# A change to a kernel

A Trainium2 kernel in raw Bass. Each change is traced through the code before it is run; then its result is given, and at the end why.

## The inputs

From the reference program:

~~~python
D_MODEL = 1024
BATCH = 1
SEQ = 1024
DEPTH = 1
DEC_BATCH = 8
DEC_SEQ = 4
PAST_LEN = 4096
PAGE_SIZE = 128
D_MIX = D_MODEL
HG_WIDTH = D_MIX // 2
HG_HEADS = 4
HG_DK = HG_WIDTH // HG_HEADS
HG_DV = HG_DK
HG_CHUNK = 64
NSA_WIDTH = D_MIX - HG_WIDTH
NSA_HEADS = 8
NSA_DK = NSA_WIDTH // NSA_HEADS
NSA_KV_HEADS = 2
NSA_GROUP = NSA_HEADS // NSA_KV_HEADS
CMP_STRIDE = 16
CMP_BLOCK = 32
CMP_PARTS = CMP_BLOCK // CMP_STRIDE
CMP_HIDDEN = 4 * NSA_DK
SLC_BLOCK = 64
SLC_TOPK = 16
WINDOW = 512
WIN_QBLOCK = 128
SLC_QBLOCK = 16
N_KV_SLOTS = 4
D_FF = 2816
CONV_W = 3
EPS = 1e-6
COL_KV = N_KV_SLOTS * NSA_KV_HEADS * NSA_DK
COL_WIN = 2 * NSA_KV_HEADS * NSA_DK
COL_GATE = 3 * NSA_HEADS
SPLITS = (HG_WIDTH, HG_WIDTH, HG_WIDTH, HG_WIDTH, NSA_WIDTH, COL_KV, COL_WIN, COL_GATE)
D_IN = 4 * HG_WIDTH + NSA_WIDTH + COL_KV + COL_WIN + COL_GATE
kernel_name = "hgrn2_nsa_convffn_hybrid_step"
_drawn_inputs = setup_inputs
def setup_inputs(seed: int = 0) -> dict:
    key = jax.random.key(seed)
    ks = jax.random.split(key, 24)
    f32 = jnp.float32
    nrm = lambda k, shape, scale=1.0: scale * jax.random.normal(k, shape, f32)
    n_pages = PAST_LEN // PAGE_SIZE
    n_used = DEC_BATCH * n_pages
    n_pool = n_used + n_used // 4
    win_len = min(WINDOW, PAST_LEN)
    page_table = jax.random.permutation(ks[3], n_pool)[:n_used].reshape(DEC_BATCH, n_pages).astype(jnp.int32)
    return {
        "x_prompt": nrm(ks[0], (BATCH, SEQ, D_MODEL)),
        "x_sample": nrm(ks[1], (DEC_BATCH, DEC_SEQ, D_MODEL)),
        "cache_nsa_kv": nrm(ks[2], (DEPTH, n_pool, PAGE_SIZE, N_KV_SLOTS, NSA_KV_HEADS, NSA_DK)),
        "cache_win_kv": nrm(ks[4], (DEPTH, DEC_BATCH, win_len, 2, NSA_KV_HEADS, NSA_DK)),
        "state_hgrn": nrm(ks[5], (DEPTH, DEC_BATCH, HG_HEADS, HG_DK, HG_DV), 0.3),
        "state_ffn_conv": nrm(ks[6], (DEPTH, DEC_BATCH, CONV_W - 1, D_FF)),
        "page_table": page_table,
        "norm1": 1.0 + nrm(ks[7], (DEPTH, D_MODEL), 0.05),
        "w_in": nrm(ks[8], (DEPTH, D_MODEL, D_IN), D_MODEL ** -0.5),
        "hg_lb_logits": nrm(ks[9], (DEPTH + 1, HG_WIDTH)),
        "hg_norm": 1.0 + nrm(ks[10], (DEPTH, HG_WIDTH), 0.05),
        "cmp_pe": nrm(ks[11], (DEPTH, 2, CMP_PARTS, CMP_STRIDE, NSA_DK), 0.5),
        "cmp_w1": nrm(ks[12], (DEPTH, 2, CMP_PARTS, CMP_STRIDE, NSA_DK, CMP_HIDDEN), (CMP_BLOCK * NSA_DK) ** -0.5),
        "cmp_w2": nrm(ks[13], (DEPTH, 2, CMP_HIDDEN, NSA_DK), CMP_HIDDEN ** -0.5),
        "w_out": nrm(ks[14], (DEPTH, D_MIX, D_MODEL), D_MIX ** -0.5),
        "norm2": 1.0 + nrm(ks[15], (DEPTH, D_MODEL), 0.05),
        "w_gate": nrm(ks[16], (DEPTH, D_MODEL, D_FF), D_MODEL ** -0.5),
        "w_val": nrm(ks[17], (DEPTH, D_MODEL, D_FF), D_MODEL ** -0.5),
        "conv_w": nrm(ks[18], (DEPTH, CONV_W, D_FF), CONV_W ** -0.5),
        "conv_b": nrm(ks[19], (DEPTH, D_FF), 0.02),
        "w_down": nrm(ks[20], (DEPTH, D_FF, D_MODEL), D_FF ** -0.5),
        "norm_f": 1.0 + nrm(ks[21], (D_MODEL,), 0.05),
    }
def setup_inputs(seed=0):
    import zlib
    import numpy as np
    out = dict(_drawn_inputs(seed))
    spreads = {}
    factors = {'conv_b': 5.743}
    for name, (base, spread) in spreads.items():
        noise = np.random.default_rng([zlib.crc32(name.encode()), seed]).standard_normal(out[name].shape)
        drawn = base * np.exp(spread * noise) if base else spread * noise
        out[name] = jnp.asarray(drawn.astype(out[name].dtype))
    for name, factor in factors.items():
        out[name] = (out[name] * factor).astype(out[name].dtype)
    return out
~~~

## The kernel

This version passes the check below. Parts that the changes do not touch are left out, as marked.

~~~python
from contextlib import ExitStack
import concourse.bass as bass
from concourse import mybir
F32 = mybir.dt.float32
F32R = mybir.dt.float32r
I32 = mybir.dt.int32
U32 = mybir.dt.uint32
ALU = mybir.AluOpType
ACT = mybir.ActivationFunctionType
AX = mybir.AxisListType
P = 128
D = 1024
KD = D // P
# ... lines 14 to 39 left out
class Steps:
    def __init__(self, eng, sem, base=0):
        self.eng, self.sem, self.base, self.n = eng, sem, base, 0
    def __call__(self, ins):
        self.n += 1
        ins.then_inc(self.sem, 1)
        self.eng.wait_ge(self.sem, self.base + self.n)
# ... lines 47 to 52 left out
    at = np.arange(P + DT)
# ... lines 54 to 75 left out
def project_in(nc, io, keep, scratch, consts_sb):
# ... lines 77 to 83 left out
    LW = D_IN - 6 * HGW
# ... lines 85 to 98 left out
    with ExitStack() as ctx:
        sb = lambda name, shape, dt=F32: ctx.enter_context(nc.sbuf_tensor(name, shape, dt))
        sem = lambda name: counted(ctx.enter_context(nc.semaphore(name)), consts_sb["used"][1])
        with ExitStack() as place:
# ... lines 103 to 122 left out
        raw = sb("raw1", [P, KD, LW])
# ... lines 124 to 149 left out
        def evacuate(eng, u, kind, g, a, n0, nw, copy, gate=None, lows=None):
            eng.wait_ge(unit_ready, u + 1)
# ... lines 152 to 155 left out
            elif kind == "fm":
# ... lines 157 to 159 left out
            else:
                j = u - first_tm
                if j >= 4:
                    eng.wait_ge(stored[j % 4], 16 * (j // 4))
                r = rows(a)
                if stacked(u):
                    lows(copy(stage[0:r, j % 4, 0:nw], b[0:r, 0:nw]))
# ... lines 167 to 169 left out
        def evacuated(eng, u):
            for v in (u - 1, u):
                eng.wait_ge(kept[on_act[v]], nth[v])
        def high_part(j):
# ... lines 174 to 177 left out
            nc.scalar.copy(wH[:, j % 2, :, 0:w], raw[:, :, 0:w]).then_inc(wH_ready, 1)
        def rest(j):
            w = GROUPS[j][1]
            nc.vector.wait_ge(wH_ready, j + 1)
            nc.vector.tensor_tensor(wL[:, j % 2, :, 0:w], raw[:, :, 0:w], wH[:, j % 2, :, 0:w].bitcast(F32), ALU.subtract
# ... lines 183 to 223 left out
        def _(pool):
            for j, (c, w) in enumerate(GROUPS):
                if j >= 1:
                    pool.wait_ge(wL_ready, j)
                pool.dma_start(raw[:, :, 0:w], io["w_in"][0].rearrange("(k p) n -> p k n", p=P)[:, :, c:c + w]).then_inc(w_in_s, 16)
# ... lines 229 to 308 left out
        def _(dve):
# ... lines 310 to 366 left out
            lows = Steps(dve, low_added)
# ... lines 368 to 383 left out
            for u, (kind, g, a, n0, nw) in enumerate(units):
# ... lines 385 to 390 left out
                if not on_act[u]:
                    evacuate(dve, u, kind, g, a, n0, nw, lambda o, i: nc.vector.tensor_copy(o, i), lows=lows)
# ... lines 393 to 446 left out
def prompt_attention(nc, io, keep, scratch, consts_sb):
# ... lines 448 to 460 left out
        for kind, qt in [(CMP, 0)] + [(kind, qt) for qt in range(NQ) for kind in (SLC, WND)]:
# ... lines 462 to 498 left out
    with ExitStack() as ctx:
        sb = lambda name, shape, dt=F32: ctx.enter_context(nc.sbuf_tensor("a4_" + name, shape, dt))
        sem = lambda name: ctx.enter_context(nc.semaphore("p4_" + name))
# ... lines 502 to 527 left out
        t_ready, h_ready, l_ready, pv_ready = (sem(n) for n in ("t_ready", "h_ready", "l_ready", "pv_ready"))
# ... lines 529 to 533 left out
        def fill_released(eng, f):
            u = fill_unit[f]
            b = f - u.fill0
            if u.kind == CMP:
                eng.wait_ge(cs_ready, u.fills * u.g + b + 1)
            else:
                eng.wait_ge(e_ready, u.head0 + (b + 1) * u.per)
# ... lines 541 to 601 left out
        def _(act):
# ... lines 603 to 606 left out
            def second_high(i):
# ... lines 608 to 610 left out
                elif i in (2, 3):
# ... lines 612 to 614 left out
            def probabilities(u, b):
# ... lines 616 to 621 left out
                if b == 0 and u.dense >= 4:
                    v = dense[u.dense - 4]
                    act.wait_ge(t_ready, v.group0 + len(v.blocks))
# ... lines 625 to 628 left out
            def high_of(u, k):
                G = u.group0 + k
                act.wait_ge(t_ready, G + 1)
                src = pt[G % 3][:].rearrange("p b c -> p (b c)")
                if u.pair and k == u.groups - 1:
                    if u.qt + u.g > 0:
                        act.wait_ge(pv_ready, pv_before[u.n - 2 if u.qt else u.n - 3])
                    nc.scalar.copy(PcH[:], src).then_inc(h_ready, 1)
                else:
                    if G >= 3:
                        act.wait_ge(pv_ready, pv_of_group[G - 3])
                    nc.scalar.copy(PTH[:, G % 3, :], src).then_inc(h_ready, 1)
# ... lines 641 to 669 left out
        def _(dve):
# ... lines 671 to 676 left out
            def second_low(i):
# ... lines 678 to 682 left out
                elif i in (2, 3):
# ... lines 684 to 688 left out
            def maximum(u, b):
# ... lines 690 to 702 left out
                elif u.per == 2:
# ... lines 704 to 722 left out
            def rest_of(u, k):
                G = u.group0 + k
                dve.wait_ge(h_ready, G + 1)
                src = pt[G % 3][:].rearrange("p b c -> p (b c)")
                hi, lo = (PcH[:], PcL[:]) if u.pair and k == u.groups - 1 else (PTH[:, G % 3, :], PTL[:, G % 3, :])
                nc.vector.tensor_tensor(lo, src, hi.bitcast(F32), ALU.subtract).then_inc(l_ready, 1)
# ... lines 729 to 756 left out
        def _(pe):
# ... lines 758 to 790 left out
            def turn(u, k):
                G = u.group0 + k
                if G >= 3:
                    pe.wait_ge(l_ready, G - 2)
                elif G == 0:
# ... lines 796 to 807 left out
                last.then_inc(t_ready, 1)
            def values(u, k):
# ... lines 810 to 812 left out
                pe.wait_ge(l_ready, G + 1)
# ... lines 814 to 851 left out
def project_out(nc, io, keep, scratch, consts_sb):
    ident, hf = consts_sb["ident"], keep["hf"]
    with ExitStack() as ctx:
        sb = lambda name, shape: ctx.enter_context(nc.sbuf_tensor("a5_" + name, shape, F32))
        sem = lambda name: ctx.enter_context(nc.semaphore("p5_" + name))
# ... lines 857 to 865 left out
        py = [ctx.enter_context(nc.psum_tensor(f"py{i}", [P, 512], F32)) for i in range(4)]
# ... lines 867 to 877 left out
        first_w = lambda i: keep["raw"][:, 4 * i:4 * i + 4, 0:P]
# ... lines 879 to 890 left out
        def arrived(eng, t):
            if t < FRONT:
                eng.wait_ge(soft[f"p5_front_in{t}"], 48)
            else:
                eng.wait_ge(o_in[ring(t)], 48 * ((t - FRONT) // 3 + 1) - (16 if t == NT - 1 else 0))
        @block.sync
        def _(sp):
# ... lines 898 to 915 left out
            for h in range(2):
                sp.dma_start(keep["raw"][:, :, P * h:P * h + P], io["w_gate"][0].rearrange("(k p) n -> p k n", p=P)[:, :, FF // 2 * h:FF // 2 * h + P]
# ... lines 918 to 1002 left out
        def _(dve):
# ... lines 1004 to 1036 left out
            lows = Steps(dve, low_added)
# ... lines 1038 to 1042 left out
            for t in range(NT):
# ... lines 1044 to 1054 left out
                for h in range(2):
# ... lines 1056 to 1060 left out
                    if t == NT - 1:
                        lows(nc.vector.tensor_tensor(xt, xt, py[2 * (t % 2) + h][r:2 * r, :], ALU.add))
# ... lines 1063 to 1133 left out
def feed_forward(nc, io, keep, scratch, consts_sb):
# ... lines 1135 to 1202 left out
    with ExitStack() as ctx:
        sb = lambda name, shape, dt=F32: ctx.enter_context(nc.sbuf_tensor("a6_" + name, shape, dt))
        sem = lambda name: ctx.enter_context(nc.semaphore("p6_" + name))
# ... lines 1206 to 1208 left out
        with ExitStack() as views:
# ... lines 1210 to 1213 left out
            with ExitStack() as same:
# ... lines 1215 to 1221 left out
        S = sb("S", [P, 2, 4, P])
        mt = sb("mt", [P, 2, 3, 2, HW])
        raw = [keep["raw"], keep["raw1"]]
# ... lines 1225 to 1250 left out
        (nf_in, sum_ready, ms_ready, root_ready, root_step, scaled, out_ready, act_out, t_out) = (sem(n) for n in (
            "nf_in", "sum_ready", "ms_ready", "root_ready", "root_step", "scaled", "out_ready", "act_out", "t_out"))
# ... lines 1253 to 1270 left out
        def part_of_w(q, r):
            k, side = {M1: (0, 0), M2: (1, 0), M4: (1, 1), M7: (0, 1), M3: (1, 0)}[r]
            return raw[q % 2][:, 4 * k:4 * k + 4, P * side:P * side + P]
# ... lines 1274 to 1288 left out
        def released(eng, n):
            u, g = n // NGR, n % NGR
            if g < NGR - 1:
                eng.wait_ge(g_used, (NGR - 1) * u + g + 1)
            else:
                eng.wait_ge(d_ready, 4 * u + 4)
# ... lines 1295 to 1300 left out
        def _(sp):
            w_up = [io[w][0].rearrange("(k p) n -> p k n", p=P) for w in ("w_gate", "w_val")]
            def raw_in(q):
# ... lines 1304 to 1308 left out
                for h in range(2):
                    col = FF // 2 * h + P * i
                    sp.dma_start(raw[q % 2][:, :, P * h:P * h + P], w_up[q % 2][:, :, col:col + P]).then_inc(wu_in[q % 2], 16)
# ... lines 1312 to 1338 left out
            def acts_in(n):
# ... lines 1340 to 1342 left out
                elif n >= 3:
# ... lines 1344 to 1385 left out
            for t in range(5):
# ... lines 1387 to 1391 left out
                elif t0 < T:
# ... lines 1393 to 1445 left out
        def _(act):
# ... lines 1447 to 1459 left out
            def split(items):
                for what, *x in items:
                    (high_of_w if what == "w" else high_of_b)(*x)
# ... lines 1463 to 1481 left out
            def high_w(n):
# ... lines 1483 to 1485 left out
                elif n == STEPS - 1:
# ... lines 1487 to 1530 left out
            split(head_act[None])
            for x in order:
# ... lines 1533 to 1535 left out
                split(ahead(x, head_act))
# ... lines 1537 to 1584 left out
        def _(dve):
# ... lines 1586 to 1615 left out
            def split(items):
                for what, *x in items:
                    {"w": low_of_w, "b": low_of_b, "less": block_difference, "third": third_sum, "fourth": fourth_sum,
                     "sums": weight_sums}[what](*x)
# ... lines 1620 to 1675 left out
            def down_sum(n):
# ... lines 1677 to 1684 left out
                elif u == 4:
# ... lines 1686 to 1688 left out
                elif u == 5:
# ... lines 1690 to 1733 left out
            def means(step, a, b, squared):
                dve.wait_ge(ss_ready, squared)
                nc.vector.tensor_reduce(ms[:, a:b], ss[:, a:b, :], AX.X, ALU.add).then_inc(sum_ready, 1)
                dve.wait_ge(sum_ready, step)
# ... lines 1738 to 1756 left out
            split(head_dve[None])
            for x in order:
# ... lines 1759 to 1761 left out
                split(ahead(x, head_dve))
# ... lines 1763 to 1826 left out
        def _(pe):
# ... lines 1828 to 1886 left out
            def bank_free(u, o):
                if u == 0:
                    pe.wait_ge(*((kept, kept_at[LAST - 1, M4, 1]) if o == 0 else (added, len(by_dve))))
                elif u <= 2:
# ... lines 1891 to 1895 left out
            for n in range(6 * NGR):
                u, g = n // NGR, n % NGR
                operands(n)
                for o in range(4):
# ... lines 1900 to 1904 left out
                    elif o == 3:
# ... lines 1906 to 1948 left out
def select(nc, io, keep, scratch, consts_sb):
    ident = consts_sb["ident"]
    z = scratch["z_tok"]
    NS = 8
# ... lines 1953 to 1955 left out
    with ExitStack() as ctx:
        sb = lambda name, shape, dt=F32: ctx.enter_context(nc.sbuf_tensor("a5_" + name, shape, dt))
        sem = lambda name: counted(ctx.enter_context(nc.semaphore("p7_" + name)), consts_sb["used"][7])
# ... lines 1959 to 2304 left out
        def _(pe):
# ... lines 2306 to 2395 left out
            def turn_keys(e):
                if e == 0:
                    pe.wait_ge(a_kv_in, 64)
                elif e >= 2:
# ... lines 2400 to 2422 left out
            ready(0)
            values(0, 0)
            small_scores(1)
            values(0, 1)
            window_turn(0)
            choose(1)
            values(0, 2)
            importance(1)
            side_values(0)
            expand(1)
            values(0, 3)
            turn(1)
            ready(1)
            turn_keys(0)
            turn_keys(1)
            values(1, 0)
            turn_keys(2)
            turn_keys(3)
            values(1, 1)
            pe.wait_ge(kL_ready, 4)
            window(1)
            window_score(1)
            values(1, 2)
            window_turn(1)
            values(1, 3)
            side_values(1)
def compress_and_scan(nc, io, keep, scratch, consts_sb):
    ident = consts_sb["ident"]
    kcT_p, vc_p = keep["kcT_p"], keep["vc_p"]
    z = scratch["z_tok"]
    NS = 8
    NU = DB + 1
    SLOTS = 4
    NC = T // P
    NH1 = NC + 1
    NN = HH * NH1
    NL = len(HALVES)
    with ExitStack() as ctx:
        sb = lambda name, shape, dt=F32: ctx.enter_context(nc.sbuf_tensor("a3_" + name, shape, dt))
        sem = lambda name: counted(ctx.enter_context(nc.semaphore("p3_" + name)), consts_sb["used"][3])
        X, XP = keep["X"], keep["XP"]
        sb("X_room", [P, 4, 2, 2, 512]), sb("behind_X", [P, 16])
        sb("w1L_room", W1_SHAPE, F32R), sb("w1H_room", W1_SHAPE, F32R), sb("ws_room", [P, 8, 2, 256], F32R)
        w1, w1L, w1H, ws = keep["w1"], keep["w1L"], keep["w1H"], keep["ws"]
        SPLIT = 6
        XH, XL = (sb(n, [P, 2, 2, 512], F32R) for n in ("XH", "XL"))
        sb("behind_XL", [P, 32])
        KTH, KTL = (sb(n, [P, 512], F32R) for n in ("KTH", "KTL"))
        SH, SL = (sb(n, [P, 2, 256], F32R) for n in ("SH", "SL"))
        qpS, qpH = (sb(n, [P, 2, 5 * 32], F32R) for n in ("qpS", "qpH"))
        hs = sb("hs", [P, 2, 2, NG, 256])
        w2 = sb("w2", [P, 2, 2, DK])
        bias = sb("bias", [P, 4])
# ... lines 2476 to 2482 stand in the diff
        qblk = keep["qblk"]
        q_raw = sb("q_raw", [P, R, DT])
        sx, sxl = sb("sx", [64, 2, 512]), sb("sxl", [64, 512])
        kvc = sb("kvc", [P, 512])
        akq = sb("akq", [P, 4, 3, P])
        vin = sb("vin", [P, 4, P])
        gin = sb("gin", [P, 4, P])
        W = sb("W", [P, 2, NL, P])
        EA, QA, KE = (sb(n, [P, 2, P]) for n in ("EA", "QA", "KE"))
        QAm = sb("QAm", [P, DB, DT])
        KEt = sb("KEt", [P, 2, P])
        hmask = sb("hmask", [P, 6, 32])
        prod = sb("prod", [P, 6, 32])
        attT = sb("attT", [P, 2, P])
        attTd = sb("attTd", [DT, DT])
        KEtd = sb("KEtd", [DT, P])
        vsel = sb("vsel", [DT, DB, P])
        S = sb("S", [P, 2, P])
        S0 = sb("S0", [P, DB, P])
        ob = sb("ob", [P, 3, P])
        osq = sb("osq", [P, P])
        rowsel = sb("rowsel", [DT, DB])
        tokb = sb("tokb", [P, DB, DT])
        normw = sb("normw", [P, HGW])
        pt = ctx.enter_context(nc.psum_tensor("cpt", [P, 512], F32))
        hg = ctx.enter_context(nc.psum_tensor("chg", [P, 512], F32))
        taps = [ctx.enter_context(nc.psum_tensor(f"ctaps{m}", [P, 512], F32)) for m in range(2)]
        joint = ctx.enter_context(nc.psum_tensor("cjoint", [P, 512], F32))
        plain = [ctx.enter_context(nc.psum_tensor(f"cplain{m}", [P, 512], F32)) for m in range(2)]
        st = ctx.enter_context(nc.psum_tensor("cst", [P, 512], F32))
        w_in, q_in = sem("w_in"), sem("q_in")
        x_in = [consts_sb["soft"][f"p3_x_in{i}"] for i in range(SLOTS)]
# ... lines 2515 to 2521 stand in the diff
        s_ready, s_kept, c_ready, c_kept = (sem(n) for n in ("s_ready", "s_kept", "c_ready", "c_kept"))
        hs_ready = [sem("hs_ready0"), sem("hs_ready1")]
        s_added = sem("s_added")
        s_out2 = [sem("s_out20"), sem("s_out21")]
        qa_step = sem("qa_step")
        rows_kept, rows_turned = sem("rows_kept"), sem("rows_turned")
        c_out = sem("c_out")
        v_out = [sem(f"v_out{i}") for i in range(SLOTS)]
        xp_in = [sem(f"xp_in{i}") for i in range(4)]
        sx_in0, sx_in1 = (consts_sb["soft"][f"p7_sx_in{i}"] for i in range(2))
        hc_in, copies_out, s_out, s0_in, s0_out = (sem(n) for n in ("hc_in", "copies_out", "s_out", "s0_in", "s0_out"))
        hg_in = [sem(f"hg_in{i}") for i in range(4)]
        o_out = [sem(f"o_out{i}") for i in range(3)]
        sub_ready, exp_ready, w_ready, a_done, post_step, a_kept = (sem(n) for n in (
            "sub_ready", "exp_ready", "w_ready", "a_done", "post_step", "a_kept"))
        b_done, o_kept, s_ready2, sq_ready, sc_step, o_ready, vs_ready = (sem(n) for n in (
            "b_done", "o_kept", "s_ready2", "sq_ready", "sc_step", "o_ready", "vs_ready"))
        d_done, d_kept = sem("d_done"), sem("d_kept")
        block = ctx.enter_context(nc.Block())
        cache = io["cache_nsa_kv"][0].rearrange("n (c t) s g d -> (n c) (t s g d)", t=2)
        LAST = NS * NU
        PAIRS = NS * DB
        NSC = PAIRS // 2
        def split(at, g, a):
            s4 = pt[:].rearrange("p (h a n) -> p h a n", h=2, a=2)[DK * g:DK * g + DK]
            return s4[:, :, a, :] if at < PAIRS else s4[:, 0, a, 0:NCP]
        def part_of(x, at, g, a):
            if at >= PAIRS:
                return x[DK * a:DK * a + DK, NCP * g:NCP * g + NCP]
            return x[DK * a:DK * a + DK, :].rearrange("p (h g n) -> p h g n", h=2, g=NG)[:, :, g, :]
        parts = [(g, a) for g in range(NG) for a in range(2)]
        def unit(n):
            h, k = n // NH1, n % NH1
            return h, k, (DT if k == NC else P), (T if k == NC else k * P)
        def halves(x, h):
            return x.rearrange("p (b t) -> p b t", t=2 * h)
        def levels(n):
            return [(l, half) for l, half in enumerate(HALVES) if unit(n)[1] < NC or 2 * half <= DS]
        def decode(n):
            return unit(n)[1] == NC
        def turn_free(eng, at, kind):
            if kind == 0 and 1 <= at <= PAIRS:
# ... lines 2564 to 2575 stand in the diff
            eng.wait_ge(v_out[j % SLOTS], 16 * (j // SLOTS + 1))
        def states(n):
            return sum(unit(i)[1] < NC for i in range(n + 1))
        @block.gpsimd
        def _(pool):
            def differences(n):
                h, k, r, _ = unit(n)
                pool.wait_ge(hg_in[n % 4], 48 * (n // 4 + 1))
                if n >= 2:
                    pool.wait_ge(a_done, n - 1)
                a = akq[:, n % 4, 0, 0:r]
                for l, half in levels(n):
                    x, w = halves(a, half), halves(W[:, n % 2, l, 0:r], half)
                    mid = x[:, :, half - 1:half].to_broadcast([P, r // (2 * half), half])
                    nc.gpsimd.tensor_tensor(w[:, :, 0:half], mid, x[:, :, 0:half], ALU.subtract)
                    nc.gpsimd.tensor_tensor(w[:, :, half:], x[:, :, half:], mid, ALU.subtract)
                e = DS if decode(n) else P
                x = a.rearrange("p (b t) -> p b t", t=e)
                nc.gpsimd.tensor_tensor(KE[:, n % 2, 0:r].rearrange("p (b t) -> p b t", t=e), x[:, :, e - 1:e].to_broadcast([P, r // e, e]), x,
                                        ALU.subtract).then_inc(sub_ready, 1)
                if decode(n):
                    if h >= 1:
                        pool.wait_ge(d_done, 2 * h)
                    nc.gpsimd.tensor_tensor(vsel[:], vin[0:DT, n % 4].unsqueeze(1).to_broadcast([DT, DB, P]),
                                            rowsel[:].unsqueeze(2).to_broadcast([DT, DB, P]), ALU.mult).then_inc(vs_ready, 1)
            def scaled(n):
                h, k, r, _ = unit(n)
                g, o = gin[0:r, n % 4], ob[0:r, n % 3]
                pool.wait_ge(sq_ready, n + 1)
                step = Steps(pool, sc_step, n)
                step(nc.gpsimd.tensor_tensor(g, g, normw[0:r, h * P:(h + 1) * P], ALU.mult))
                nc.gpsimd.tensor_tensor(o, o, g, ALU.mult).then_inc(o_ready, 1)
            def gather(j):
                if j == SLOTS - 1:
                    pool.wait_ge(ws_ready, 2)
                else:
                    slot_free(pool, j - SLOTS)
                for half in range(2):
                    i = 8 * half + j % NS
                    nc.gpsimd.indirect_dma_start(X[:, j % SLOTS, half].rearrange("p t n -> p (t n)"), None, cache,
                                                 bass.IndirectOffsetOnAxis(ap=idx[:, j // NS, i:i + 1], axis=0)).then_inc(x_in[j % SLOTS], 16)
            def add_scores(n):
                pool.wait_ge(s_kept, n + 1)
                nc.gpsimd.tensor_tensor(sx[:, n % 2, :], sx[:, n % 2, :], sxl[:], ALU.add).then_inc(s_added, 1)
            differences(0)
            differences(1)
            pool.wait_ge(hc_in, 64)
            for at in range(LAST):
                if at + 3 < PAIRS:
                    gather(at + 3)
                if at % 2 == 0:
                    if at >= 2:
                        scaled(at // 2 - 1)
                    if 2 <= at <= PAIRS:
                        add_scores(at // 2 - 1)
                elif (at + 3) // 2 < NN:
# ... lines 2632 to 2634 left out
        def _(sp):
# ... lines 2636 to 2650 left out
            def states_out(n):
# ... lines 2652 to 2655 left out
                elif decode(n):
# ... lines 2657 to 2663 left out
            def prompt_rows(s):
                sp.wait_ge(mm_ready[0], PAIRS - NS + s + 1)
# ... lines 2666 to 2668 left out
            def first_scores():
                for j in (PAIRS - 4, PAIRS - 3):
# ... lines 2671 to 2676 left out
            def second_scores():
                for j in (PAIRS - 2, PAIRS - 1):
# ... lines 2679 to 2684 left out
            def third_values():
                sp.wait_ge(mm_ready[1], PAIRS + 4)
                for i in range(SLOTS):
                    sp.wait_ge(v_out[i], 16 * (PAIRS // SLOTS))
                sp.dma_start(keep["room2"][:], scratch["v_s"][0, 2]).then_inc(consts_sb["soft"]["p7_v_in2"], 16)
            def first_values(c):
                sp.wait_ge(mm_ready[1], (PAIRS + 6, LAST)[c])
                sp.dma_start(keep["V7"][c][:], scratch["v_s"][0, c]).then_inc(consts_sb["soft"][f"p7_v_in{c}"], 16)
            def first_blocks():
                sp.wait_ge(s_ready, PAIRS)
# ... lines 2695 to 2718 left out
            for at in range(LAST):
# ... lines 2720 to 2726 left out
                if at + 1 < PAIRS:
                    values(at + 1)
                if PAIRS - NS < at <= PAIRS:
                    prompt_rows(at - PAIRS + NS - 1)
                if at == PAIRS + 1:
                    first_scores()
                    first_blocks()
                if at == PAIRS + 2:
                    second_scores()
                if at == PAIRS + 6:
                    third_values()
                if at == PAIRS + 7:
# ... lines 2739 to 2741 left out
                if at % 2 == 0 and at >= 2:
# ... lines 2743 to 2749 left out
                    if at <= PAIRS:
# ... lines 2751 to 2757 left out
            for i in range(SLOTS):
                sp.wait_ge(v_out[i], 16 * (PAIRS // SLOTS))
# ... lines 2760 to 2765 left out
        def _(act):
            flat = lambda x, s: x[:, s].rearrange("p k q h -> p (k q h)")
            def exponentials(n):
                r = unit(n)[2]
                act.wait_ge(sub_ready, n + 1)
                if n >= 2:
                    act.wait_ge(o_kept, n - 1)
                    act.wait_ge(s_ready2, states(n - 2))
                    if decode(n - 2):
                        act.wait_ge(d_kept, 2 * ((n - 2) // NH1) + 2)
                ls = levels(n)
                w = W[:, n % 2, ls[0][0]:NL, 0:r]
                nc.scalar.activation(w, w, ACT.Exp)
                nc.scalar.activation(EA[:, n % 2, 0:r], akq[:, n % 4, 0, 0:r], ACT.Exp)
                nc.scalar.activation(KE[:, n % 2, 0:r], KE[:, n % 2, 0:r], ACT.Exp).then_inc(exp_ready, 1)
            def squares(n):
                r = unit(n)[2]
                act.wait_ge(o_kept, n + 1)
                nc.scalar.activation(osq[0:r], ob[0:r, n % 3], ACT.Square, accum_out=keep["hg_ss"][0:r, n % NH1, n // NH1:n // NH1 + 1]).then_inc(sq_ready, 1)
            def keep_taps(u):
                act.wait_ge(mm_ready[0], NS * u + NS)
                if u >= 1:
                    act.wait_ge(c_ready, 2 * (u - 1) + 1)
                for m in range(2):
                    nc.scalar.copy(hs[:, 0, m].rearrange("p g n -> p (g n)"), taps[m][:]).then_inc(taps_kept, 1)
            def prompt_hidden_rows(k):
                act.wait_ge(mm_ready[k], LAST)
                nc.scalar.copy(prow[:, k, :], (taps, plain)[k][0][:, 0:256]).then_inc(rows_kept, 1)
            def hidden(u, k):
                if u == 0:
                    act.wait_ge(bias_kept, 1)
                if k == 0:
                    act.wait_ge(even_ready, 2 * u + 2)
                else:
                    act.wait_ge(mm_ready[1], NS * u + NS)
                    if u >= 1:
                        act.wait_ge(c_ready, 2 * (u - 1) + 2)
                for m in range(2):
                    x = hs[:, k, m].rearrange("p g n -> p (g n)")
                    last = nc.scalar.activation(x, x if k == 0 else plain[m][:], ACT.Silu, bias=bias[:, 2 * k + m:2 * k + m + 1])
                last.then_inc(hs_ready[k], 1)
            def hidden_prompt(k):
                act.wait_ge(rows_turned, k + 1)
                for m in range(2):
                    last = nc.scalar.activation(hs[:, k, m, :, 0:NCP], (taps, plain)[k][1][:, P * m:P * m + P].rearrange("p (g n) -> p g n", g=NG),
                                                ACT.Silu, bias=bias[:, 2 * k + m:2 * k + m + 1])
                last.then_inc(hs_ready[k], 1)
            def keep_scores(n):
                act.wait_ge(s_ready, 2 * (n + 1))
                if n >= 1:
                    act.wait_ge(s_added, n)
                if n >= 2:
# ... lines 2818 to 2839 stand in the diff
                last.then_inc(h_ready[k], 1)
            def high_sum(at):
                act.wait_ge(sum_ready, at + 1)
                nc.scalar.copy(SH[:, at % 2, :], raw[:, 0:256]).then_inc(sumH_ready, 1)
            def keys_high(at):
                act.wait_ge(t_ready[2], at + 1)
                if at >= 1:
                    act.wait_ge(s_ready, at)
# ... lines 2848 to 2868 stand in the diff
            keys_high(0)
            nc.scalar.copy(ws[:, 1:NS, 0, :], keep["wsum"][:, 1:NS, :]).then_inc(wsH_ready, 1)
            exponentials(0)
            for at in range(LAST):
                u, s = at // NS, at % NS
                if at % 2 == 0 and 2 <= at <= PAIRS:
                    keep_scores(at // 2 - 1)
                high_parts(at + 1, (lambda: keep_taps(u)) if s == NS - 1 and u < DB else None)
                if s == NS - 1:
                    for k in range(2):
                        if u < DB:
                            hidden(u, k)
                        else:
                            prompt_hidden_rows(k)
                if at % 2 == 0 and at // 2 + 1 < NN:
                    exponentials(at // 2 + 1)
                if at % 2 == 1:
                    squares(at // 2)
            for k in range(2):
                hidden_prompt(k)
        @block.vector
        def _(dve):
            forget(dve, consts_sb["used"][1])
            flat = lambda x, s: x[:, s].rearrange("p k q h -> p (k q h)")
            def weigh(n):
                r = unit(n)[2]
                k, q = akq[:, n % 4, 2, 0:r], akq[:, n % 4, 1, 0:r]
                dve.wait_ge(exp_ready, n + 1)
                for l, half in levels(n):
                    w = halves(W[:, n % 2, l, 0:r], half)
                    nc.vector.tensor_tensor(w[:, :, 0:half], w[:, :, 0:half], halves(k, half)[:, :, 0:half], ALU.mult)
                    nc.vector.tensor_tensor(w[:, :, half:], w[:, :, half:], halves(q, half)[:, :, half:], ALU.mult)
                nc.vector.tensor_tensor(KE[:, n % 2, 0:r], KE[:, n % 2, 0:r], k, ALU.mult)
                last = nc.vector.tensor_tensor(QA[:, n % 2, 0:r], EA[:, n % 2, 0:r], q, ALU.mult)
                if decode(n):
                    last.then_inc(qa_step, 1)
                    dve.wait_ge(qa_step, n // NH1 + 1)
                    last = nc.vector.tensor_tensor(QAm[:], QA[:, n % 2, 0:r].unsqueeze(1).to_broadcast([P, DB, DT]), tokb[:], ALU.mult)
                last.then_inc(w_ready, 1)
            posts = Steps(dve, post_step)
            def pairs(n):
                dve.wait_ge(a_done, n + 1)
                if decode(n):
                    nc.vector.tensor_copy(KEtd[:], hg[0:DT, P:2 * P])
                    posts(nc.vector.tensor_tensor(prod[0:DT, 0:3, :], hg[0:DT, 0:96].rearrange("p (l t) -> p l t", l=3), hmask[0:DT, 3:6, :], ALU.mult))
                    nc.vector.tensor_reduce(attTd[:], prod[0:DT, 0:3, :].rearrange("p l t -> p t l"), AX.X, ALU.add).then_inc(a_kept, 1)
                    return
                t = attT[:, n % 2, :]
                posts(nc.vector.tensor_tensor(prod[:], hg[:, 0:192].rearrange("p (l t) -> p l t", l=6), hmask[:], ALU.mult))
                nc.vector.tensor_copy(t[0:64, 64:P], hg[0:64, 192 + 64:192 + P])
                for b in range(2):
                    nc.vector.tensor_copy(t[64 * b:64 * b + 32, 64 * b + 32:64 * b + 64], hg[64 * b:64 * b + 32, 192 + 64 * b + 32:192 + 64 * b + 64])
                nc.vector.tensor_copy(KEt[:, n % 2, :], hg[:, 320:448])
                for b in range(4):
                    r = slice(32 * b, 32 * b + 32)
                    last = nc.vector.tensor_reduce(t[r, r], prod[r].rearrange("p l t -> p t l"), AX.X, ALU.add)
                last.then_inc(a_kept, 1)
            def results(n):
                h, k, r, _ = unit(n)
                dve.wait_ge(b_done, n + 1)
                if n >= 3:
                    dve.wait_ge(o_out[n % 3], 16 * (n // 3))
                at = 256 if decode(n) else 0
                nc.vector.tensor_copy(ob[0:r, n % 3], hg[0:r, at:at + P]).then_inc(o_kept, 1)
                if k == 0:
                    if h >= 2:
                        dve.wait_ge(s_out, 16 * (h - 1))
                    nc.vector.tensor_copy(S[:, h % 2, :], hg[:, P:2 * P]).then_inc(s_ready2, 1)
                elif k < NC:
                    s = S[:, h % 2, :]
                    nc.vector.scalar_tensor_tensor(s, s, EA[:, n % 2, P - 1:P], hg[:, P:2 * P], ALU.mult, ALU.add).then_inc(s_ready2, 1)
            def decoded(n, half):
                h = n // NH1
                dve.wait_ge(d_done, 2 * h + half + 1)
                for b in range(4 * half, 4 * half + 4):
                    last = nc.vector.scalar_tensor_tensor(S0[:, b, :], S0[:, b, :], EA[:, n % 2, DS * b + DS - 1:DS * b + DS],
                                                          hg[:, P * (b % 4):P * (b % 4) + P], ALU.mult, ALU.add)
                last.then_inc(d_kept, 1)
            def keep_blocks(u):
                dve.wait_ge(c_ready, 2 * u + 2)
                if u == DB:
                    nc.vector.tensor_scalar(kcT_p[:], st[0:DK, 0:P].rearrange("p (g n) -> p g n", g=NG)[:, :, 0:NCP - 1], SCALE, None, ALU.mult)
                    nc.vector.tensor_copy(vc_p[0:NCP - 1].rearrange("p g d -> p (g d)"), st[0:NCP - 1, 256:384]).then_inc(c_kept, 1)
                    return
                if u >= 1:
                    dve.wait_ge(c_out, 16 * u)
                nc.vector.tensor_copy(kvc[:], st[:]).then_inc(c_kept, 1)
# ... lines 2956 to 2968 stand in the diff
                nc.vector.tensor_tensor(SL[:, at % 2, :], raw[:, 0:256], SH[:, at % 2, :].bitcast(F32), ALU.subtract).then_inc(l_ready[0], 1)
            def keys(at):
                dve.wait_ge(kh_ready, at + 1)
                nc.vector.tensor_tensor(KTL[:], pt[:], KTH[:].bitcast(F32), ALU.subtract).then_inc(kt_ready, 1)
            def low_taps(s, n):
                dve.wait_ge(wsH_ready, n)
                nc.vector.tensor_tensor(ws[:, s, 1, :], keep["wsum"][:, s, :], ws[:, s, 0, :].bitcast(F32), ALU.subtract).then_inc(ws_ready, 1)
            def join_taps(u):
                for m in range(2):
                    dve.wait_ge(taps_kept, 2 * u + m + 1)
                    dve.wait_ge(even_ready, 2 * u + m)
                    x = hs[:, 0, m]
                    boths(nc.vector.tensor_tensor(both[:], x[:, :, 0:P], x[:, :, P:2 * P], ALU.add))
                    boths(nc.vector.tensor_tensor(x[:, :, P:2 * P - 1], x[:, :, 0:P - 1], x[:, :, P + 1:2 * P], ALU.add))
                    nc.vector.tensor_tensor(x[:, :, 0:P], joint[:, 256 * m:256 * m + 256].rearrange("p (g n) -> p g n", g=NG), both[:], ALU.subtract
                                            ).then_inc(even_ready, 1)
            def block_maxima(G, at):
                dve.wait_ge((sx_in0, sx_in1)[G], 64)
                x = keep[f"room{G}"][:, 0:PAST].rearrange("p (sah j c) -> p j sah c", j=64, c=2)
                nc.vector.tensor_reduce(keep["bm"][:, G, at], x[:, at], AX.XY, ALU.max)
            def queries(u):
                if u >= 2:
                    dve.wait_ge(s_ready, NS * (u - 1))
                nc.vector.tensor_copy(qpS[:, u % 2, 32:64], qblk[:, u, :])
                nc.vector.tensor_copy(qpH[:, u % 2, 32:64], qblk[:, u, :]).then_inc(qp_ready, 1)
                dve.wait_ge(qp_ready, 2 * u + 1)
                nc.vector.tensor_tensor(qpS[:, u % 2, 96:128], qblk[:, u, :], qpH[:, u % 2, 32:64].bitcast(F32), ALU.subtract).then_inc(qp_ready, 1)
            low_part(0, 0)
            for s in range(SPLIT, NS):
                dve.wait_ge(w1H_ready, s - SPLIT + 1)
                nc.vector.tensor_tensor(flat(w1L, s), flat(w1, s), flat(w1H, s).bitcast(F32), ALU.subtract).then_inc(w1L_ready, 1)
            nc.vector.memset(attT[:], 0.0)
            nc.vector.memset(keep["hg_ss"][:], 1.0)
            nc.vector.memset(ones[:], 1.0)
            nc.vector.memset(qpH[:].bitcast(F32), 0.0)
            nc.vector.memset(qpS[:].bitcast(F32), 0.0)
            nc.vector.memset(qblk[:], 0.0).then_inc(q_ready, 1)
            dve.wait_ge(q_ready, 1)
            low_part(0, 1)
            low_sum(0)
            low_taps(slice(0, 1), 1)
            keys(0)
            low_taps(slice(1, NS), 2)
            dve.wait_ge(row_ready, 1)
            nc.vector.tensor_copy(brow[:, 0:256], hg[0:2, 0:256])
            nc.vector.tensor_copy(brow[:, 256:512], st[0:2, 0:256]).then_inc(row_kept, 1)
            dve.wait_ge(q_in, 32)
            for g in range(NG):
                last = nc.vector.tensor_copy(qblk[DK * g:DK * g + DK, :, 16 * g:16 * g + 16].rearrange("p b (t r) -> p r b t", r=R),
                                             q_raw[DK * g:DK * g + DK].rearrange("p r (b t) -> p r b t", t=DS))
# ... lines 3019 to 3026 left out
            for at in range(LAST):
# ... lines 3028 to 3037 left out
                if at + 1 < PAIRS:
# ... lines 3039 to 3068 left out
        def _(pe):
            def turn(at, kind):
                if at >= LAST or (kind == 2 and at >= PAIRS):
                    return
                if kind == 0 and at < PAIRS:
                    pe.wait_ge(x_in[at % SLOTS], 32 * (at // SLOTS + 1))
                elif kind == 0:
                    pe.wait_ge(xp_in[at % 4], 16 * ((at - PAIRS) // 4 + 1))
                turn_free(pe, at, kind)
                if at >= PAIRS:
                    for a in range(2):
                        last = nc.tensor.transpose(pt[:, P * a:P * a + NCP], XP[0:NCP, at - PAIRS, a, P * kind:P * kind + P], ident[0:NCP, 0:NCP])
# ... lines 3081 to 3085 left out
                last.then_inc(t_ready[kind], 1)
            three = lambda wH, wL, xH, xL: enumerate(((wH, xH), (wL, xH), (wH, xL)))
            def project_prompt(at, k):
# ... lines 3089 to 3091 left out
                for q in range(2):
                    for part, (v, y) in three(w(w1H, q), w(w1L, q), x(XH, q), x(XL, q)):
# ... lines 3094 to 3096 left out
            def project_first(at):
                u, s = at // NS, at % NS
                pe.wait_ge(l_ready[0], at + 1)
# ... lines 3100 to 3106 left out
                for m in range(2):
                    rows = slice(m * P, m * P + P)
                    out = taps[m][:].rearrange("p (g y n) -> p g y n", g=NG, y=2)
                    for q, y in ((0, O), (1, E)):
                        for part, (w, x) in three(w1H[:, s, 0, q, rows], w1L[:, s, 0, q, rows], XH[:, at % 2, 0, y], XL[:, at % 2, 0, y]):
# ... lines 3112 to 3123 left out
            def project_second(at, m):
                u, s = at // NS, at % NS
                pe.wait_ge(l_ready[1], at + 1)
# ... lines 3127 to 3135 left out
                for q, h, c in ((0, 0, 0), (0, 1, 256), (1, 0, 256), (1, 1, 1)):
                    for part, (w, x) in three(w1H[:, s, 1, q, rows], w1L[:, s, 1, q, rows], XH[:, at % 2, 1, c:c + 256], XL[:, at % 2, 1, c:c + 256]):
# ... lines 3138 to 3141 left out
            def turn_prompt(k):
                pe.wait_ge(rows_kept, k + 1)
                for m in range(2):
                    last = nc.tensor.transpose((taps, plain)[k][1][:, P * m:P * m + P], prow[:, k, P * m:P * m + P], ident[:])
                last.then_inc(rows_turned, 1)
            def score(at):
# ... lines 3148 to 3153 left out
                elif s % 2 == 0:
# ... lines 3155 to 3195 left out
            def bias_column():
                pe.wait_ge(row_kept, 1)
                for c in range(4):
                    last = nc.tensor.matmul(hg[:, 2 * c:2 * c + 2], brow[:, P * c:P * c + P], ones[:], start=True, stop=True)
# ... lines 3200 to 3263 left out
            for at in range(LAST):
# ... lines 3265 to 3286 left out
                elif at % 2 == 0:
                    decode_products(n)
                elif decode(n):
# ... lines 3290 to 3301 left out
def hybrid_step(nc, io):
    with ExitStack() as ctx:
        sb = lambda name, shape: ctx.enter_context(nc.sbuf_tensor(name, shape, F32))
# ... lines 3305 to 3328 left out
        with ExitStack() as mid:
            keep["kcT_p"] = mid.enter_context(nc.sbuf_tensor("kcT_p", [DK, NG, NCP - 1], F32))
            keep["vc_p"] = mid.enter_context(nc.sbuf_tensor("vc_p", [NCP - 1, NG, DK], F32))
            with ExitStack() as views:
# ... lines 3333 to 3335 left out
            with ExitStack() as later:
                with ExitStack() as raw:
                    keep["room0"] = raw.enter_context(nc.sbuf_tensor("room0", [P, PAST + DS], F32))
                    keep["room1"] = raw.enter_context(nc.sbuf_tensor("room1", [P, PAST + DS], F32))
                    keep["room2"] = raw.enter_context(nc.sbuf_tensor("room2", [P, DB // 2, 2, 4, P], F32))
                keep["X"] = later.enter_context(nc.sbuf_tensor("X", [P, 4, 2, 2, 512], F32))
                later.enter_context(nc.sbuf_tensor("behind_X", [P, 16], F32))
                with ExitStack() as raw:
                    keep["w1"] = raw.enter_context(nc.sbuf_tensor("w1", W1_SHAPE, F32))
                keep["w1L"], keep["w1H"] = (later.enter_context(nc.sbuf_tensor(n, W1_SHAPE, F32R)) for n in ("w1L", "w1H"))
                with ExitStack() as raw:
                    keep["XP"] = raw.enter_context(nc.sbuf_tensor("XP", [P, 8, 2, 256], F32))
                keep["wsum"] = keep["X"][:, 3].rearrange("p h t n -> p (h t n)").rearrange("p (s n) -> p s n", n=256)
                keep["ws"] = later.enter_context(nc.sbuf_tensor("ws", [P, 8, 2, 256], F32R))
            with ExitStack() as views:
# ... lines 3351 to 3353 left out
            for i, before in enumerate((18384, 26576)):
                with ExitStack() as views:
                    views.enter_context(nc.sbuf_tensor(f"before_V{i}", [P, before], F32))
                    keep["V7"].append(views.enter_context(nc.sbuf_tensor(f"V7_{i}", [P, DB // 2, 2, 4, P], F32)))
            with ExitStack() as views:
# ... lines 3359 to 3363 left out
            with ExitStack() as low:
# ... lines 3365 to 3369 left out
            with ExitStack() as both:
                at = lambda stack, name, shape, dt=F32: stack.enter_context(nc.sbuf_tensor(name, shape, dt))
                with ExitStack() as views:
# ... lines 3373 to 3378 left out
                with ExitStack() as views:
# ... lines 3380 to 3382 left out
                with ExitStack() as views:
                    keep["w5b"] = at(views, "w5b", [P, 4, D])
                at(both, "room2_place", [P, DB // 2, 2, 4, P])
                with ExitStack() as views:
                    keep["o_front"], keep["x_front"] = (at(views, n, [P, 2, D]) for n in ("o_front", "x_front"))
                with ExitStack() as views:
# ... lines 3389 to 3398 left out
        with ExitStack() as high:
            at = lambda stack, name, shape, dt=F32: stack.enter_context(nc.sbuf_tensor(name, shape, dt))
            HW = TOK // 4
            with ExitStack() as views:
# ... lines 3403 to 3411 left out
            with ExitStack() as views:
                keep["raw1"] = at(views, "raw_odd", [P, KD, 2 * P])
                keep["U"] = [at(views, f"U{i}", [P, 2 + T + DB * (2 + DS)]) for i in range(2)]
            with ExitStack() as views:
# ... lines 3416 to 3420 left out
            with ExitStack() as front:
                keep["conv_rows"] = at(front, "conv_rows", [P, FF])
            keep["raw"] = at(high, "raw", [P, KD, 2 * P])
            b0b = at(high, "b0b", [P, 1, 2, 4, HW], F32R)
            at(high, "behind_b0b", [P, 8])
            with ExitStack() as views:
# ... lines 3427 to 3461 left out
~~~

## The check

Each version is built for the chip and then run in the instruction-level simulator with its race detector on. The run must end, and the outputs must be finite and agree with the reference within bounds. A version can fail by a data race, a semaphore race, a deadlock, NaN or inf, wrong values, a read of memory that it has not written, or a refusal by the build. The simulator fills memory that was never written with NaN and refuses most reads of bytes that still belong to an earlier tile.

## Change 1, to the kernel above

~~~diff
--- before.py
+++ after.py
@@ -2476,7 +2476,8 @@
         with ExitStack() as views:
             brow = views.enter_context(nc.sbuf_tensor("a3_brow", [2, 512], F32))
         prow = sb("prow", [P, 2, 256])
-        raw = sb("raw", [P, 512])
+        raws = [sb("raw", [P, 512])[:], prow[:].rearrange("p k n -> p (k n)")]
+        raw = raws[0]
         both = sb("both", [P, NG, P])
         ones = sb("ones", [2, 2])
         pe2, idx = keep["pe2"], keep["idx"]
@@ -2515,7 +2516,8 @@
         row_ready, row_kept, bias_ready, bias_kept, q_ready = (sem(n) for n in ("row_ready", "row_kept", "bias_ready", "bias_kept", "q_ready"))
         w1H_ready, w1L_ready, wsH_ready, ws_ready = sem("w1H_ready"), sem("w1L_ready"), sem("wsH_ready"), sem("ws_ready")
         t_ready = [sem(f"t_ready{i}") for i in range(3)]
-        raw_ready, low0_ready, sum_ready, sumH_ready = (sem(n) for n in ("raw_ready", "low0_ready", "sum_ready", "sumH_ready"))
+        low0_ready, sum_ready, sumH_ready = (sem(n) for n in ("low0_ready", "sum_ready", "sumH_ready"))
+        raw_ready = [sem("raw_ready0"), sem("raw_ready1")]
         h_ready, l_ready, mm_ready = ([sem(f"{n}{k}") for k in range(2)] for n in ("h_ready", "l_ready", "mm_ready"))
         kt_ready, taps_kept, both_step, even_ready = (sem(n) for n in ("kt_ready", "taps_kept", "both_step", "even_ready"))
         kh_ready, qp_ready = sem("kh_ready"), sem("qp_ready")
@@ -2564,12 +2566,10 @@
                 eng.wait_ge(kt_ready, at)
             elif kind == 0 and at > PAIRS:
                 eng.wait_ge(l_ready[1], at)
-            elif kind == 1 and at < PAIRS:
-                eng.wait_ge(raw_ready, at + 1)
+            elif kind and at < PAIRS:
+                eng.wait_ge(raw_ready[kind - 1], at + 1)
             elif kind == 1:
                 eng.wait_ge(l_ready[0], at + 1)
-            elif kind == 2:
-                eng.wait_ge(l_ready[1], at + 1)
         def slot_free(eng, j):
             for kind in range(3):
                 eng.wait_ge(t_ready[kind], j + 1)
@@ -2818,22 +2818,22 @@
                     act.wait_ge(s_out2[n % 2], 16 * (n // 2))
                 nc.scalar.copy(sx[:, n % 2, :], st[0:64, :])
                 nc.scalar.copy(sxl[:], st[64:P, :]).then_inc(s_kept, 1)
-            def raw_copy(at):
-                act.wait_ge(t_ready[0], at + 1)
+            def raw_copy(at, k):
+                act.wait_ge(t_ready[k], at + 1)
                 if at >= 1:
-                    act.wait_ge(l_ready[0], at)
+                    act.wait_ge(l_ready[k], at)
                 for g, a in parts:
-                    last = nc.scalar.copy(part_of(raw[:], at, g, a), split(at, g, a))
-                last.then_inc(raw_ready, 1)
+                    last = nc.scalar.copy(part_of(raws[k], at, g, a), split(at, g, a))
+                last.then_inc(raw_ready[k], 1)
             def high_part(at, k):
-                if k == 1 or at >= PAIRS:
+                if at >= PAIRS:
                     act.wait_ge(t_ready[k], at + 1)
                 else:
-                    act.wait_ge(raw_ready, at + 1)
+                    act.wait_ge(raw_ready[k], at + 1)
                 if at >= 2:
                     act.wait_ge(mm_ready[k], at - 1)
-                if k == 0 and at < PAIRS:
-                    nc.scalar.copy(XH[:, at % 2, 0, :], raw[:]).then_inc(h_ready[0], 1)
+                if at < PAIRS:
+                    nc.scalar.copy(XH[:, at % 2, k, :], raws[k]).then_inc(h_ready[k], 1)
                     return
                 for g, a in parts:
                     last = nc.scalar.copy(part_of(XH[:, at % 2, k, :], at, g, a), split(at, g, a))
@@ -2848,21 +2848,24 @@
                 nc.scalar.copy(KTH[:], pt[:]).then_inc(kh_ready, 1)
             def high_parts(at, between=None):
                 if at < PAIRS:
-                    raw_copy(at)
+                    raw_copy(at, 0)
                 if at < LAST:
                     high_part(at, 0)
                 if between:
                     between()
+                if at < PAIRS:
+                    raw_copy(at, 1)
                 if at < LAST:
                     high_part(at, 1)
                 if at < PAIRS:
                     high_sum(at)
                     keys_high(at)
-            raw_copy(0)
+            raw_copy(0, 0)
             high_part(0, 0)
             act.wait_ge(consts_sb["soft"]["p3_w1_in"], 64)
             for s in range(SPLIT, NS):
                 nc.scalar.copy(flat(w1H, s), flat(w1, s)).then_inc(w1H_ready, 1)
+            raw_copy(0, 1)
             high_part(0, 1)
             nc.scalar.copy(ws[:, 0:1, 0, :], keep["wsum"][:, 0:1, :]).then_inc(wsH_ready, 1)
             high_sum(0)
@@ -2956,13 +2959,15 @@
             lows, boths = Steps(dve, low0_ready), Steps(dve, both_step)
             def low_part(at, k):
                 dve.wait_ge(h_ready[k], at + 1)
-                if k == 1 or at >= PAIRS:
+                if at >= PAIRS:
                     for g, a in parts:
                         high = part_of(XH[:, at % 2, k, :], at, g, a)
                         last = nc.vector.tensor_tensor(part_of(XL[:, at % 2, k, :], at, g, a), split(at, g, a), high.bitcast(F32), ALU.subtract)
                     last.then_inc(l_ready[k], 1)
+                elif k == 1:
+                    nc.vector.tensor_tensor(XL[:, at % 2, 1, :], raws[1], XH[:, at % 2, 1, :].bitcast(F32), ALU.subtract).then_inc(l_ready[1], 1)
                 else:
-                    lows(nc.vector.tensor_tensor(XL[:, at % 2, 0, :], raw[:], XH[:, at % 2, 0, :].bitcast(F32), ALU.subtract))
+                    lows(nc.vector.tensor_tensor(XL[:, at % 2, 0, :], raw, XH[:, at % 2, 0, :].bitcast(F32), ALU.subtract))
                     nc.vector.tensor_tensor(raw[:, 0:256], raw[:, 0:256], raw[:, 256:512], ALU.add).then_inc(sum_ready, 1)
             def low_sum(at):
                 dve.wait_ge(sumH_ready, at + 1)
~~~

### Trace

1. The hunks, in order.
- Allocation: `raw` becomes `raws[0]`, an access pattern; `raws[1]` is `prow` flattened to [128, 512] fp32. No new SBUF.
- Semaphores: `raw_ready` becomes a pair, one more semaphore.
- `turn_free`: for `at < PAIRS`, kind 1 waits `raw_ready[0]`, kind 2 waits `raw_ready[1]`; the kind 2 wait on `l_ready[1]` is removed. Touches PSUM bank `pt`.
- `raw_copy`, `high_part`: take `k`; kind 1 goes `pt` to `raws[1]` to `XH[:, at % 2, 1, :]`.
- `high_parts` and the ScalarE preamble: `raw_copy(at, 1)` is inserted before `high_part(at, 1)`.
- `low_part`: for `k == 1`, `at < PAIRS`, one subtraction reads `raws[1]` in place of four that read `pt`.

2. Counts. `NS = 8`, `DB = 8`, `NU = 9`, so `PAIRS = 64`, `LAST = 72`. `raw_copy(at, k)` runs for `at = 0` in the preamble and for 1..63 through `high_parts(at + 1)`, so each `raw_ready[k]` ends at 64. The largest wait is `at + 1 = 64`, from `high_part(63, k)` and `turn_free(63, kind)`. `h_ready[1]` and `l_ready[1]` still get one increment per `at`. All waits are reachable, and each semaphore has one incrementing engine.

3. Bank `pt`. Can PE overwrite kind 1 data while it is read, or can two engines meet in the bank?
- Old readers of kind 1 for `at < 64`: ScalarE `high_part` and VectorE `low_part`. New reader: `raw_copy(at, 1)` alone, after `t_ready[1] >= at + 1`.
- `turn(at, 2)` waits `raw_ready[1] >= at + 1`, attached to the last of four copies. The Trainium skill, page "PSUM — Partial Sum Buffer", states that the ScalarE queue is strict FIFO and that an increment attached to an instruction fires on its completion. Kind 0 releases `turn(at, 1)` in the same way through `raw_ready[0]`.
- `turn(0, 2)` waits 1, `turn(30, 2)` waits 31, `turn(63, 2)` waits 64. `turn` returns early for `kind == 2 and at >= PAIRS`, so the missing kind 2 branch there is never reached.
- `turn(64, 0)` waits `kt_ready >= 64`; `turn(65, 0)` waits `l_ready[1] >= 65`; `turn(64, 1)` waits `l_ready[0] >= 65`. These are unchanged, and the prompt path still reads `pt` from both engines in order through `h_ready`.

4. The removed wait `l_ready[1] >= at + 1` on PE. What else did it order? PE's `project_second` has its own `pe.wait_ge(l_ready[1], at + 1)`. `keys_high(at)` writes `KTH` after `t_ready[2]` and `s_ready >= at`; `keys(at - 1)` read `KTH` before `kt_ready` reached `at`, which gates `turn(at, 0)` and hence `t_ready[2]`. `keys(at)` writes `KTL` after `kh_ready`, behind `s_ready`. None of these chains passes through the removed wait.

5. Buffer `raws[1]` across trips.
- `raw_copy(at, 1)` writes four parts, partitions `64a..64a+64`, columns of group `g` in both halves `h`: all 128 × 512 elements are written before any read.
- `high_part(at, 1)` reads it on the same engine after `raw_ready[1] >= at + 1`.
- `low_part(at, 1)` reads it after `h_ready[1] >= at + 1`.
- `raw_copy(at + 1, 1)` overwrites it after `l_ready[1] >= at + 1`, which follows the VectorE read and, through `h_ready[1]`, the ScalarE read.
- `XH[:, at % 2, 1]` is still guarded by `mm_ready[1] >= at - 1`, and `XL[:, at % 2, 1]` by the same wait through `h_ready[1]`.

6. First write to `prow` moves from the end of the phase to the preamble. `brow` is allocated inside `with ExitStack() as views`, which closes before `prow = sb("prow", [P, 2, 256])`. The released bytes are the next free ones, so `prow` (2048 B per partition) lies on `brow` (512 × 4 = 2048 B, partitions 0 and 1). The kernel uses this pattern elsewhere for deliberate aliases, such as `w1` under `w1L`. Before the change `prow` was first written by `prompt_hidden_rows` after `mm_ready[k] >= 72`, long after `brow` was dead. Is `brow` dead at `raw_copy(0, 1)`?

7. Life of `brow`. VectorE writes it after `dve.wait_ge(row_ready, 1)`, then increments `row_kept`; PE `bias_column` waits `row_kept >= 1` and reads `brow[:, P * c:P * c + P]` in four matmuls. The VectorE order is `low_part(0, 1)`, `low_sum(0)`, `low_taps`, `keys(0)`, `low_taps`, then the two `brow` copies.
- `raw_copy(0, 1)` and both its readers come before `low_part(0, 1)` completes. `keys(0)` waits `kh_ready >= 1`, raised on ScalarE after `raw_copy(0, 1)` and `high_part(0, 1)`. The subtraction in `low_part(0, 1)` reads these bytes on VectorE itself and the `brow` copies overwrite them later in the same queue. Its increment of `l_ready[1]` no longer reaches `keys(0)` through `turn(0, 2)`; only `row_ready` could carry it, and its source is left out. This write-after-read is doubtful but same-engine.
- `raw_copy(1, 1)` is the next write: part `a = 0` covers partitions 0..63, columns 0..511 over both `g`, which includes all of `brow`.

8. Waits in front of `raw_copy(1, 1)`. It waits `t_ready[1] >= 2` and `l_ready[1] >= 1`. Earlier on ScalarE in `high_parts(1)`: `t_ready[0] >= 2`, `l_ready[0] >= 1`, `raw_ready[0] >= 2`. `exponentials(0)` waits `sub_ready`.
- `l_ready[1] >= 1` is raised by `low_part(0, 1)`, and `l_ready[0] >= 1` by `low_sum(0)`; both precede the `brow` copies.
- `turn(1, 0)` waits `kt_ready >= 1` from `keys(0)`, also before the copies. `turn(1, 1)` waits `raw_ready[0] >= 2` only.
- ScalarE waits `bias_kept` only in `hidden(0, k)`, at loop trip 7, after `raw_copy(1, 1)` to `raw_copy(8, 1)`.
- No printed wait orders `raw_copy(1, 1)` after `row_kept` or after the reads of `bias_column`. The position of `bias_column()` in the PE program, lines 3200 to 3263, is left out. A `bias_column` placed before `turn(1, 1)` would give an order through `t_ready[1]`, as the Trainium skill, page "TensorE: Matmul & The Clock Gate", states that matmuls end in program order; the printed lines do not show that placement.
On the printed lines, the ScalarE write to `prow` is unordered with the VectorE write and the PE read of `brow`.

9. End of the phase. `prompt_hidden_rows(k)` writes `prow[:, k, :]` after `mm_ready[k] >= 72`. The last read as `raws[1]` is `low_part(63, 1)`. `high_part(71, 1)` earlier on ScalarE waits `mm_ready[1] >= 70`, which follows `project_second` trips that waited `l_ready[1] >= 64`. That reuse is closed for both `k`.

10. Deadlock. `raw_copy(at, 1)` adds the wait `l_ready[1] >= at`. `low_part(at - 1, 1)` needs only `h_ready[1] >= at`, raised earlier in the ScalarE queue; the old `turn(at - 1, 2)` demanded the same count sooner. `turn(at, 2)` is released earlier than before. No cycle appears.

11. Operands and values. The new subtraction has two SBUF inputs, both starting at partition 0, so the rule on differing start partitions is met. `part_of` and `.copy` accept the access pattern form, since `raw[:]` was one. `XH` is rounded from an exact fp32 copy in the same layout, so values are unchanged.

12. Weighing. The `pt` hand-over, the `raws[1]` cycle and the late reuse of `prow` close by quoted waits. The open fault is the alias of `prow` with `brow`: `raw_copy(1, 1)` writes bytes that VectorE writes and `bias_column` reads, with no printed wait between them. The race detector should flag the unordered pair early in the phase. A pass needs the omitted PE order to put `bias_column` before `turn(1, 1)`. The forecast is a data race.

Verdict before the run: it fails with a data race (chance of passing: 40 in 100).

### Result

The version failed with a data race.

~~~text
RaceCondition: Single-core race (core 0)
WRITE(a3_brow) without proper synchronization with prior op READ(a3_prow) which is DVE instruction #188, but this WRITE is only synchronized with DVE instructions through #187.
Prior Instruction I-7588 : DVE TensorTensor wait:S[p3_h_ready1]>=1 out=[dt.float32r@a3_XL_set+512:[[2048, 128], [1, 512]]] in=[dt.float32@a3_prow_set:[[512, 128], [1, 512]], dt.float32@a3_XH_set+512:[[2048, 128], [1, 512]]] op=AluOpType.subtract  update:S[p3_l_ready1]++1
Current Instruction I-7598 : DVE TensorCopy wait:S[p3_row_ready]>=1 out=[dt.float32@a3_brow_set:[[512, 2], [1, 256]]] in=[dt.float32@chg_set:[[512, 2], [1, 256]]] 
~~~

## Trying a fix

Step 7 found it: #188, I-7588, is the `low_part(0, 1)` read of `a3_prow`; I-7598, the first `brow` copy, is ordered only through #187. Step 8's ScalarE overwrite shares the alias. Moving `brow` into late-written `hs` cures the alias.

~~~diff
--- before.py
+++ after.py
@@ -2474,6 +2474,5 @@
         w2 = sb("w2", [P, 2, 2, DK])
         bias = sb("bias", [P, 4])
-        with ExitStack() as views:
-            brow = views.enter_context(nc.sbuf_tensor("a3_brow", [2, 512], F32))
+        brow = hs[0:2, 1, 0].rearrange("p g n -> p (g n)")
         prow = sb("prow", [P, 2, 256])
         raws = [sb("raw", [P, 512])[:], prow[:].rearrange("p k n -> p (k n)")]
~~~

`brow` no longer shares bytes with `prow`, and its 512 columns fit `hs[:, 1, 0]` exactly. `hidden(0, 1)` first writes there, after ScalarE's `bias_kept` wait in `hidden(0, 0)`, so the bias reads likely precede it. No wait, count or allocation after it changes. The remaining risks are a left-out early alias of `hs`, a left-out use of `brow` and a second race hidden by the first; a pass is likely. Chance of passing: 82 in 100.

The patched version passed the check.

The run confirms that the check finds no race with `brow` in `hs[0:2, 1, 0]`; the patched version was not run on a chip. The patch cures the alias with `prow`, adds no wait and keeps the whole change. It gives up nothing shown. That the bias reads precede `hidden(0, 1)`, and that nothing left out aliases `hs` early, were guesses at left-out lines. Step 8's pair was never reported by a run.

## Why change 1 failed

The rule comes from the message: VectorE's queue order is not counted as synchronisation for this pair, so a wait or an explicit drain must cover the read. Before the change, `prow` was first touched by `prompt_hidden_rows`, after `mm_ready[k]` reached `LAST`.

For this pair likely only the checker objects. The Trainium skill, page "VectorE: DVE Perf Modes", reports a same-engine hazard measured for a read after a write; here the write follows the read.

The trace in hindsight. The trace reached the outcome through the right alias but blamed another pair. Step 6 decided it by placing `prow` on `brow`. Step 4 asked what the removed wait ordered and left out the chain that mattered: `low_part(0, 1)` through `l_ready[1]`, `turn(0, 2)`, `t_ready[2]`, `keys_high(0)` and `kh_ready` to `keys(0)`. Step 7 named the reported pair and the cut chain, then set it aside as "doubtful but same-engine". The message settles that doubt: `row_ready` does not cover the read, and queue order does not count.

Steps 8 and 12 rested on the left-out position of `bias_column()`. Their second fault, `raw_copy(1, 1)` against the write and reads of `brow`, stays unsettled for the failing version, since that run reported only the other pair. The patched version cannot have it, because `brow` no longer shares bytes with `prow`. The condition for a pass in step 12 would not have sufficed.

To carry over. When a change starts using an SBUF buffer earlier, check which released allocation shares its bytes and find a chain of waits, drains or barriers between every two accesses to shared bytes by different instructions (two DMAs apart), one under each name, of which at least one is a write. Include a read followed by a write on the same engine, and chains that ran through a wait the change removed.
